# A change to a kernel

A Trainium2 kernel in raw Bass. Each change is traced through the code before it is run; then its result is given, and at the end why.

## The inputs

From the reference program:

~~~python
D_MODEL = 1024
BATCH = 1
SEQ = 512
DEPTH = 1
MEM_LEN = 256
MLA_HEADS = 8
QK_NOPE = 64
QK_ROPE = 32
V_HEAD = 64
Q_LORA = 256
KV_LORA = 256
ROPE_THETA = 10000.0
Q_BLOCK = 128
S5_GROUP_CH = 16
S5_WIDTH = 512
S5_GROUPS = S5_WIDTH // S5_GROUP_CH
S5_STATE = 64
DT_MIN = 1e-3
DT_MAX = 1e-1
XATTN_HEADS = 4
XATTN_HEAD_DIM = 128
N_EXPERTS = 64
TOP_K = 8
N_EXPERT_GROUPS = 8
TOPK_GROUPS = 4
EXPERT_FF = 256
SHARED_FF = 256
ROUTED_SCALE = 2.5
MOE_BLOCK = 128
LN_EPS = 1e-5
RMS_EPS = 1e-6
DEEPNORM_ALPHA = (2.0 * DEPTH) ** 0.25
DEEPNORM_BETA = (8.0 * DEPTH) ** -0.25
IN_SIZES = (Q_LORA, KV_LORA, QK_ROPE, S5_WIDTH, D_MODEL, D_MODEL)
IN_WIDTH = sum(IN_SIZES)
IN_OFFSETS = tuple(int(v) for v in np.cumsum(IN_SIZES)[:-1])
_first_inputs = first_inputs
_narrow_inputs = first_inputs
D_MIX = D_MODEL
D_A = D_MIX // 2
D_B = D_MIX - D_A
HEAD_DIM = 64
H_A = D_A // HEAD_DIM
H_B = D_B // HEAD_DIM
N_KV = 2
GQA = H_B // N_KV
D_KV = N_KV * HEAD_DIM
CHUNK = 128
N_GATES = 3
def setup_inputs(seed=0):
    out = dict(first_inputs(seed))
    for name, value in second_inputs(seed + 1).items():
        if name != "x":
            out[name + "_2"] = value
    return out
def setup_inputs(seed=0):
    import zlib
    import numpy as np
    out = dict(_drawn_inputs(seed))
    spreads = {}
    factors = {}
    for name, (base, spread) in spreads.items():
        noise = np.random.default_rng([zlib.crc32(name.encode()), seed]).standard_normal(out[name].shape)
        drawn = base * np.exp(spread * noise) if base else spread * noise
        out[name] = __import__('jax').numpy.asarray(drawn.astype(out[name].dtype))
    for name, factor in factors.items():
        out[name] = (out[name] * factor).astype(out[name].dtype)
    return out
~~~

## The kernel

This version passes the check below. Parts that the changes do not touch are left out, as marked.

~~~python
from contextlib import ExitStack
import numpy as np
import concourse.bass as bass
from concourse import mybir
F32 = mybir.dt.float32
I32 = mybir.dt.int32
U32 = mybir.dt.uint32
ALU = mybir.AluOpType
ACT = mybir.ActivationFunctionType
AX = mybir.AxisListType.X
P = 128
T = 512
NT = T // P
D = 1024
KD = D // P
NMEM = 256
H1, NOPE, ROPE = 8, 64, 32
XH, XD = 4, 128
NG, NS, NCH = 32, 64, 16
NST = NG * NS // P
NE, TOPK, NGRP, TOPG = 64, 8, 8, 4
CAP = 96
NOV = T * TOPK // CAP
# ... lines 24 to 30 stand in the diff
RSCALE = 2.5
BIG = 1.0e30
MAGIC = 12582912.0
MAGIC12 = 3072.0
TWO_PI_HI = 6.28125
TWO_PI_LO = 0.0019353071795864769
# ... lines 37 to 40 left out
COLS = {}
def _cols():
    at = 0
# ... lines 44 to 47 left out
        COLS[name] = (at, n)
# ... lines 49 to 51 left out
ROWS = ["ln1_g", "ln1_b", "ln2_g", "ln2_b", "ln3_g", "ln3_b", "final", "gmlp_norm", "gate_b", "router_bias"]
NORM = {"hq": 0, "mem": 4, "ln1": 6, "ln2": 10, "h2": 14, "h4": 18, "final": 22}
def _requests():
# ... lines 55 to 58 left out
            n += 1
    r += [(8, 4), (12, 4), (8, 4)]
    for k in (4, 4):
        for _ in range(k):
            r.append((n % 8, 1))
            n += 1
# ... lines 65 to 76 stand in the diff
            assert key not in self.n, key
            self.n[key] = k + 1
# ... lines 79 to 86 stand in the diff
        self.total = len(order)
    def full(self, name, i):
        return self.n[name, i]
    def done(self, name, i):
        return self.read[name, i]
ATT_IN = {2: 9, 5: 10}
ATT_OUT = {0: 6, 1: 7, 2: 8, 5: 9, 8: 10}
def psum_order():
    o = []
    add = lambda name, i, by: o.append((name, i, by))
# ... lines 97 to 200 left out
        add("aT", c, "act")
    add("kcc", 0, "act")
    add("vcc", 0, "act")
    for qt in range(NT):
        add("sc", qt, "dve")
    for i in range(8):
# ... lines 207 to 221 stand in the diff
    for c in range(KD):
        add("h4T", c, "act" if c % 2 else "dve")
    for f in range(FT):
        add("fg", f, "act")
        add("fu", f, "dve")
# ... lines 227 to 264 left out
def host_stream(w):
    f = np.float32
    def a_panel(m, c0, k0=0):
        k = m.shape[0] // P
        return m[:, c0:c0 + P].reshape(k, P, P).transpose(1, 0, 2).reshape(P, k * P)
    def rows(m, k, c0, n):
        return m[k * P:(k + 1) * P, c0:c0 + n]
# ... lines 272 to 279 left out
    half = ROPE // 2
# ... lines 281 to 296 left out
    vs = np.concatenate([c2["vs"], c2["vw"], w2[:, 2304:2328]], 1)
# ... lines 298 to 303 left out
    make = {
        "u": lambda i: a_panel(w_in, 544 + i * P), "hqkv": lambda i: two(w_in, i, 0),
        "krope": lambda i: a_panel(krope, 0), "q": lambda i: pair(qh, i, 4), "kn": lambda i: pair(kn, i, 4),
        "v": lambda i: two(vv, 0, 0), "gm": lambda i: a_panel(w_in, gmla0 + i * P),
        "ym": lambda i: pair(w["w_mla_o"][0], i, 2), "gs": lambda i: a_panel(w_in, gs50 + i * P),
        "glu": lambda i: np.concatenate([a_panel(glu, D + i * P), a_panel(glu, i * P)], 1),
        "mix": lambda i: rows(w["w_out"][0], i, 0, D), "kx": lambda i: a_panel(w["w_xkv"][0], i * P),
        "vx": lambda i: two(w["w_xkv"][0], i, 512), "xq": lambda i: a_panel(w["w_xq"][0], i * P),
        "xa": lambda i: rows(w["w_xo"][0], i, 0, D), "sg": lambda i: a_panel(gu, i * P),
        "su": lambda i: a_panel(gu, FF + i * P), "sd": lambda i: rows(w["w_sh_down"][0], i, 0, D),
        "uv": lambda i: rows(w2, i, 0, D), "zq": lambda i: a_panel(q2, i * P),
# ... lines 315 to 321 stand in the diff
    for n, (what, i, _) in enumerate(PANELS):
        out[n] = make[what](i)
    return out
def host_consts():
    f = np.float32
    i = np.arange(P)
    c = {}
    c["ident"] = np.eye(P, dtype=f)
# ... lines 330 to 344 left out
    at = 0
# ... lines 346 to 350 left out
def host_cols(w):
    f = np.float32
    out = np.zeros((P, COLS["width"]), f)
    def put(name, a):
        at, n = COLS[name]
        out[:, at:at + n] = a
    feat = lambda v: v.reshape(-1, P).T
    put("q_norm_g", feat(w["q_norm_g"][0]))
    put("kv_norm_g", feat(w["kv_norm_g"][0]))
    put("mem_g", feat(w["mem_ln_g"][0]))
    put("mem_b", feat(w["mem_ln_b"][0]))
# ... lines 362 to 368 stand in the diff
    put("log_dt", feat(np.repeat(w["s5_log_dt"][0], NS)))
    put("gmlp_bs", w["gmlp_bs_2"][0].T)
    for n, a in (("pos_k", w["cmp_pos_k_2"][0]), ("pos_v", w["cmp_pos_v_2"][0])):
        put(n, a.reshape(2, 16, 64).transpose(0, 2, 1).reshape(P, 16))
    inv = (f(10000.0) ** (-np.arange(0, ROPE, 2, dtype=f) / f(ROPE))).astype(f)
    fr = np.concatenate([inv, inv])
    sg = np.concatenate([-np.ones(16, f), np.ones(16, f)])
# ... lines 376 to 399 left out
def build(nc, a, out, scratch):
    plan = Plan(psum_order(), 8)
    with ExitStack() as ctx:
        def sb(name, n, dt=F32):
            return ctx.enter_context(nc.sbuf_tensor(name, [P, n], dt))
        def sem(name):
            return ctx.enter_context(nc.semaphore(name))
        bank = [ctx.enter_context(nc.psum_tensor(f"bank{i}", [P, 512], F32)) for i in range(8)]
        def tile(name, i):
            return bank[plan.where[name, i]]
        slab1, slab2, slab3, slab4 = [sb(f"slab{i}", 4096) for i in range(1, 5)]
        slab6, slab7, slab8, slab9 = [sb(f"slab{i}", 2048) for i in range(6, 10)]
        work = sb("work", 6656)
        s5x = sb("s5x", 5120)
# ... lines 414 to 416 left out
        cols = sb("cols_sb", COLS["width"])
# ... lines 418 to 420 left out
        def cst(name):
            at, n = CONST_AT[name]
            return const[:, at:at + n]
        def col(name, i):
            at, _ = COLS[name]
            return cols[:, at + i:at + i + 1]
# ... lines 427 to 429 left out
        def fm(slab, k, at=0):
            return slab[:, at + k * T:at + (k + 1) * T]
        def tm(slab, t):
            return slab[:, t * D:(t + 1) * D]
        ident = cst("ident")
# ... lines 435 to 462 left out
        def probs(v, qt, w=None):
            w = (qt + 1) * P if w is None else w
            at = (v % 2) * 1280 + pofs[qt]
            return work[:, at:at + w]
        def probsT(v):
            at = 2560 + (v % 2) * 2048
            return work[:, at:at + 2048].rearrange("p (k n) -> p k n", k=4)
# ... lines 470 to 525 left out
        q2T = slab6
        kcA = slab7[:, 0:1024].rearrange("p (j n) -> p j n", j=2)
        vcA = slab7[:, 1024:2048].rearrange("p (j n) -> p j n", j=2)
        ksT, kwT = slab8[:, 0:512], slab8[:, 512:1024]
        vsw = slab8[:, 1024:2048].rearrange("p (t n) -> p t n", t=4)
        gates = s5x[:, 800:896].rearrange("p (t n) -> p t n", t=4)
        aT = slab9
        h1k, h1v = s5x[:, 1024:1152].rearrange("p (c n) -> p c n", c=2), s5x[:, 1152:1280].rearrange("p (c n) -> p c n", c=2)
        kcT, vcR = s5x[:, 1280:1344].rearrange("p (j n) -> p j n", j=2), s5x[:, 1344:1472].rearrange("p (j n) -> p j n", j=2)
        scs = s5x[:, 1536:1536 + 1024].rearrange("p (t h n) -> p t h n", t=4, h=8)
# ... lines 536 to 542 stand in the diff
        fsilu = [fm(slab8, 0), fm(slab8, 1)]
        outb = slab1
        nmax, rsum, rinv, fac = sm(4), sm(4), sm(4), sm(4)
        var, rstd = sm(16), sm(16)
        minus_half = sm(8)
        stats = sm(2 * 12)
# ... lines 549 to 554 left out
        psum_full = sem("psum_full")
        act_evac = sem("act_evac")
        dve_evac = sem("dve_evac")
        landed = [sem(f"landed{i}") for i in range(RING)]
        in_x, in_const, in_rows = sem("in_x"), sem("in_const"), sem("in_rows")
        in_s5, in_pos, in_xtok, in_mem, in_ln, in_misc = [sem(f"in_{n}") for n in ("s5", "pos", "xtok", "mem", "ln", "misc")]
        act_step, dve_step, pool_step = sem("act_step"), sem("dve_step"), sem("pool_step")
        var_ready, rstd_ready = sem("var_ready"), sem("rstd_ready")
        sumsq_ready = sem("sumsq_ready")
        norm_ready = sem("norm_ready")
        pool_init, s5_phi, s5_frac = sem("pool_init"), sem("s5_phi"), sem("s5_frac")
        s5_tab, s5_z, s5_x, s5_used, s5_c = sem("s5_tab"), sem("s5_z"), sem("s5_x"), sem("s5_used"), sem("s5_c")
        rope_arg, rope_tab, krope_ready, khat_ready = sem("rope_arg"), sem("rope_tab"), sem("krope_ready"), sem("khat_ready")
        max_ready, probs_ready = sem("max_ready"), sem("probs_ready")
        y_ready, gelu_ready = sem("y_ready"), sem("gelu_ready")
        merged_ready = sem("merged_ready")
        x2_stored, tab_zero = sem("x2_stored"), sem("tab_zero")
        route_mask, route_addr, route_ctrl = sem("route_mask"), sem("route_addr"), sem("route_ctrl")
        ids_sent, ids_back, idx_ready = sem("ids_sent"), sem("ids_back"), sem("idx_ready")
        gathered = [sem("gathered0"), sem("gathered1")]
        gu_landed, dn_landed = [sem("gu_landed0"), sem("gu_landed1")], [sem("dn_landed0"), sem("dn_landed1")]
        y_stored = [sem("y_stored0"), sem("y_stored1")]
        xtr_full, xe_ready, gu_full, silu_ready = sem("xtr_full"), sem("xe_ready"), sem("gu_full"), sem("silu_ready")
        hid_ready, dn_full = sem("hid_ready"), sem("dn_full")
        ye_act, ye_dve = sem("ye_act"), sem("ye_dve")
        ov = {n: sem("ov_" + n) for n in ("gather", "w", "store", "xtr", "xe", "gu", "silu", "hid", "dn", "yact", "ydve", "idx")}
        ygot = [sem(f"ygot{j}") for j in range(8)]
        diag_ready, pe_combined = sem("diag_ready"), sem("pe_combined")
        combined, y_zeroed = sem("combined"), sem("y_zeroed")
        act_ready = sem("act_ready")
# ... lines 585 to 590 stand in the diff
        def uses(n):
            if n < N1:
                return n // RING + 1
            before = len([m for m in range(N1) if m % RING == slot(n)])
            return before + (n - N1) // RING + 1
        panel_at = {(w, i): n for n, (w, i, _) in enumerate(PANELS)}
# ... lines 597 to 601 left out
        def _(sp):
            sp.dma_start(xT[:, :], a["x_fm"]).then_inc(in_x, 16)
            def load_panel(n):
                if n >= RING:
                    if n < N1:
                        key = PANELS[n - RING][2]
                        sp.wait_ge(psum_full, plan.full(*key))
                    elif n - N1 >= RING:
# ... lines 610 to 612 left out
                        else:
                            sp.wait_ge(psum_full, plan.full(*key))
# ... lines 615 to 617 left out
            sp.dma_start(cols[:, :], a["cols"]).then_inc(in_const, 16)
# ... lines 619 to 630 left out
            for b in range(2):
                held = [PANELS[n][2] for n in range(N1 - RING, N1) if 6 * b <= slot(n) < 6 * b + 6]
                sp.wait_ge(psum_full, max(plan.full(*k) for k in held))
# ... lines 634 to 655 left out
            with sp.If(n_ov > 0):
                sp.dma_start(scratch["y"][NE * CAP:, :], a["zeros"].broadcast_to([NOV * CAP, D])).then_inc(y_zeroed, 16)
# ... lines 658 to 678 left out
        def _(pe):
            closed = [0]
            def free(name, i):
                key = plan.before[name, i]
                if key:
                    pe.wait_ge(act_evac if plan.by[key] == "act" else dve_evac, plan.done(*key))
            def close(mm, name, i):
                closed[0] += 1
                assert plan.full(name, i) == closed[0], (name, i, closed)
                mm.then_inc(psum_full, 1)
            def evac(name, i):
                pe.wait_ge(act_evac if plan.by[name, i] == "act" else dve_evac, plan.done(name, i))
# ... lines 691 to 693 left out
            def product(name, i, lhs, rhs, dst=None, new=True, last=True):
                if new:
                    free(name, i)
                dst = tile(name, i)[:, :] if dst is None else dst
                for k in range(len(lhs)):
                    mm = nc.tensor.matmul(dst, lhs[k], rhs[k], start=(k == 0), stop=(k == len(lhs) - 1))
                if last:
                    close(mm, name, i)
                return mm
            def turn(name, i, blocks, parts=P):
                free(name, i)
                for j, x in enumerate(blocks):
                    mm = nc.tensor.transpose(tile(name, i)[0:parts, j * P:(j + 1) * P], x, ident)
                close(mm, name, i)
# ... lines 708 to 714 left out
            def s5_out(i):
                if i % 4 == 0:
                    free("s5y", i // 4)
                pe.wait_ge(s5_x, i + 1)
                r = slice(32 * (i % 4), 32 * (i % 4) + 32)
                dst = tile("s5y", i // 4)[r, :]
                nc.tensor.matmul(dst, c_re[:, i, :], s5xr[i % 2], start=True, stop=False)
                mm = nc.tensor.matmul(dst, c_im[:, i, :], s5xi[i % 2], start=False, stop=True)
                if i % 4 == 3:
# ... lines 724 to 748 stand in the diff
                product("u", i, mcols("u", i, KD), [fm(xT, k) for k in range(KD)])
            for t in range(NT):
                if t == 0:
                    for k in range(4):
                        need("hqkv", k)
                product("hqkv", t, [fm(xT, k)[:, t * P:(t + 1) * P] for k in range(KD)],
# ... lines 755 to 788 left out
            for h in range(H1 + 2):
# ... lines 790 to 800 left out
                        mm = nc.tensor.matmul(dst[:, qt * P:(qt + 1) * P], ident, cst("causal"), start=False, stop=True)
# ... lines 802 to 815 left out
                if 1 <= h <= H1:
                    g = h - 1
                    for qt in range(NT):
                        pe.wait_ge(probs_ready, 4 * g + qt + 1)
# ... lines 820 to 845 left out
            for i in range(8):
                t, half = i // 2, i % 2
# ... lines 848 to 893 left out
            for i in range(8):
                t, half = i // 2, i % 2
# ... lines 896 to 927 left out
            for i in range(8):
                t, half = i // 2, i % 2
# ... lines 930 to 1013 left out
            for i in range(8):
                t, half = i // 2, i % 2
# ... lines 1016 to 1030 left out
                        tile("vs", t)[:, 0:280])
# ... lines 1032 to 1064 left out
                        mm = nc.tensor.matmul(tile("vcc", 0)[32 * i:32 * i + 32, 64 * j:64 * j + 64],
                                              h1v[:, c, 32 * j:32 * j + 32], cmpw2[:, 1, c, :], start=(c == 0), stop=(c == 1))
            close(mm, "vcc", 0)
            evac("kcc", 0)
            for qt in range(NT):
# ... lines 1070 to 1073 left out
                close(mm, "sc", qt)
            for k in range(4):
                need("woa", k)
            evac("aT", 3)
            for i in range(8):
                t, half = i // 2, i % 2
                product("woa", i, [fm(aT, k)[:, t * P:(t + 1) * P] for k in range(4)],
                        [panel("woa", k)[:, half * 512:half * 512 + 512] for k in range(4)])
# ... lines 1082 to 1106 stand in the diff
                    mm = nc.tensor.matmul(tile("sb", 0)[:, t:t + 1], bsq[:, c * T + t * P:c * T + (t + 1) * P],
                                          ones_f[:, 0:1], start=(c == 0), stop=(c == 3))
            close(mm, "sb", 0)
            for i in range(8):
                t, half = i // 2, i % 2
                if i == 0:
                    for k in range(4):
                        need("wob", k)
# ... lines 1115 to 1150 left out
        def _(act):
            def full(name, i):
                act.wait_ge(psum_full, plan.full(name, i))
            def copy(name, i, dst, src, scale=1.0):
                full(name, i)
                nc.scalar.activation(dst, src, ACT.Copy, scale=scale).then_inc(act_evac, 1)
            def s5_tables(i):
# ... lines 1158 to 1165 left out
                nc.scalar.activation(c, c, ACT.Sin, scale=-SIN_SCALE, bias=half_pi).then_inc(s5_tab, 1)
            astep = [0]
            def exp(name, n, m, dst, width, freed):
                act.wait_ge(max_ready, m + 1)
                if freed:
                    full(*freed)
                nc.scalar.activation(dst, tile(name, n)[:, 0:width], ACT.Exp, bias=nmax[:, m % 4:m % 4 + 1],
                                     accum_out=rsum[:, m % 4:m % 4 + 1]).then_inc(act_evac, 1)
            def sum_squares(src, dst, junk):
                nc.scalar.activation(junk, src, ACT.Square, accum_out=dst)
            act.dma_start(rope_k.bitcast(I32), a["positions"].broadcast_to([P, T])).then_inc(in_pos, 16)
# ... lines 1177 to 1179 left out
            nc.scalar.activation(dt, colr("log_dt"), ACT.Exp).then_inc(s5_c, 1)
            act.wait_ge(s5_phi, 1)
            nc.scalar.activation(mag, ardt, ACT.Exp).then_inc(s5_c, 1)
            nc.scalar.activation(sth, phi, ACT.Sin, scale=SIN_SCALE).then_inc(s5_c, 1)
            nc.scalar.activation(absf, phi, ACT.Abs).then_inc(act_step, 1)
            act.wait_ge(act_step, 1)
            nc.scalar.activation(cth, absf, ACT.Sin, scale=-SIN_SCALE, bias=half_pi).then_inc(s5_c, 1)
            astep[0] = 1
            act.wait_ge(rope_arg, 2)
            nc.scalar.activation(rope_q[:, :], rope_q[:, :], ACT.Sin, scale=col("sign", 0)).then_inc(rope_tab, 1)
            nc.scalar.activation(rope_k, rope_k, ACT.Sin, scale=col("sign", 1)).then_inc(rope_tab, 1)
# ... lines 1191 to 1193 left out
            for t in range(NT):
                copy("hqkv", t, hq[:, t, :], tile("hqkv", t)[:, :])
                act.wait_ge(act_evac, plan.done("hqkv", t))
                for b in range(2):
                    nc.scalar.activation(fm(hT, 2 * (t % 2) + b)[:, 0:256], hq[:, t, 256 * b:256 * b + 256], ACT.Square,
                                         accum_out=sumsq[:, 2 * t + b:2 * t + b + 1]).then_inc(sumsq_ready, 1)
# ... lines 1200 to 1208 left out
            for i in range(2):
                dst = khat[64:128, 4 * i * T:4 * (i + 1) * T].rearrange("p (h n) -> p h n", h=4)
                nc.scalar.activation(dst, krope[64:128, :].unsqueeze(1).broadcast_to([64, 4, T]), ACT.Copy).then_inc(khat_ready, 1)
            for c in range(4):
                full("kn", c)
                nc.scalar.activation(fm(khat, 2 * c)[0:64, :], tile("kn", c)[0:64, :], ACT.Copy)
                nc.scalar.activation(fm(khat, 2 * c + 1)[0:64, :], tile("kn", c)[64:128, :], ACT.Copy).then_inc(act_evac, 1)
# ... lines 1216 to 1288 left out
            for h in range(XH + 2):
# ... lines 1290 to 1295 left out
                if 1 <= h <= XH:
                    g = h - 1
                    for qt in (1, 3):
# ... lines 1299 to 1301 left out
                        nc.scalar.activation(probsT(g)[:, 0:2, qt * P:(qt + 1) * P],
                                             tile("xpt", 4 * g + qt)[:, 0:256].rearrange("p (k n) -> p k n", n=P),
                                             ACT.Copy).then_inc(act_evac, 1)
# ... lines 1305 to 1307 left out
            for j in range(2):
                act.dma_start(gb[:, j * D:(j + 1) * D], a["rows"][4 + j:5 + j, :].broadcast_to([P, D])).then_inc(in_ln, 16)
            for c in range(1, KD, 2):
                copy("x2T", c, fm(x2T, c), tile("x2T", c)[:, :])
            for t in range(NT):
                full("lg", t)
                nc.scalar.activation(score[:, 64 * t:64 * t + 64], tile("lg", t)[:, 0:64], ACT.Sigmoid).then_inc(act_evac, 1)
            for c in range(2):
                full("sg", c)
                nc.scalar.activation(shsig[c], tile("sg", c)[:, :], ACT.Silu).then_inc(act_evac, 1)
# ... lines 1318 to 1323 left out
            def silu(b, s_full, n_full, s_ready):
                act.wait_ge(s_full, n_full)
                nc.scalar.activation(gsilu[b], bank[2 + b][:, 0:2 * CAP], ACT.Silu).then_inc(s_ready, 1)
            def y_copy(b, s_full, n_full, s_ready):
                act.wait_ge(s_full, n_full)
                nc.scalar.activation(ye[b][0:CAP, 0:512], bank[5][0:CAP, :], ACT.Copy).then_inc(s_ready, 1)
# ... lines 1330 to 1379 left out
            for j in range(32):
                if j >= 4:
                    act.wait_ge(pe_combined, j - 3)
                nc.scalar.activation(diag[j % 4], ident, ACT.Copy, scale=wk[:, j:j + 1]).then_inc(diag_ready, 1)
            act.wait_ge(combined, 32)
            act.dma_start(wsT, a["gmlp_ws"]).then_inc(in_ln, 16)
            for t in range(NT):
                act.wait_ge(rstd_ready, H2_ROOT[t])
                at = REQUESTS[H2_ROOT[t] - 1][0]
                nc.scalar.activation(tm(hid2, t), tm(x3, t), ACT.Copy, scale=rstd[:, at:at + 1]).then_inc(norm_ready, 1)
# ... lines 1390 to 1392 left out
            act.dma_start(gb[:, 0:512], a["rows"][7:8, 0:512].broadcast_to([P, 512])).then_inc(in_ln, 16)
            act.dma_start(gb[:, D:2 * D], a["rows"][6:7, :].broadcast_to([P, D])).then_inc(in_ln, 16)
            for i in range(8):
                t, half = i // 2, i % 2
                full("uv", i)
                nc.scalar.activation((ug, vg)[half][:, t, :], tile("uv", i)[:, :], ACT.Gelu_apprx_tanh).then_inc(act_evac, 1)
            act.wait_ge(act_evac, plan.done("uv", 7))
            for t in range(NT):
                nc.scalar.activation(slab9[:, 512 * t:512 * t + 512], vg[:, t, :], ACT.Square,
                                     accum_out=sumsq[:, t:t + 1]).then_inc(sumsq_ready, 1)
# ... lines 1403 to 1406 left out
            for t in range(NT):
                full("vs", t)
                nc.scalar.activation(vsw[:, t, :], tile("vs", t)[:, 0:256], ACT.Copy)
                nc.scalar.activation(gates[:, t, :], tile("vs", t)[:, 256:280], ACT.Copy).then_inc(act_evac, 1)
            act.wait_ge(cmp_ready, 1)
            nc.scalar.activation(gates, gates, ACT.Sigmoid).then_inc(act_ready, 1)
            for c in range(4):
                full("ck", c)
                dst = (h1k, h1v)[c // 2][:, c % 2, :].rearrange("p (j n) -> p j n", j=2)[:, :, 0:NC_]
                nc.scalar.activation(dst, tile("ck", c)[:, 0:62].rearrange("p (j n) -> p j n", j=2),
                                     ACT.Gelu_apprx_tanh).then_inc(act_evac, 1)
            act.wait_ge(dve_evac, plan.done("sv", 7))
# ... lines 1419 to 1421 left out
            for j in range(2):
                r = slice(64 * j, 64 * j + 64)
                i = nc.scalar.activation(kcT[r, j, 0:NC_], tile("kcc", 0)[r, 0:NC_], ACT.Copy)
            i.then_inc(act_evac, 1)
            copy("vcc", 0, vcR, tile("vcc", 0)[:, 0:128].rearrange("p (j n) -> p j n", j=2))
            for qt in range(NT):
                act.wait_ge(cmp_exp, qt + 1)
                nc.scalar.activation(scs[:, qt, :, 0:NC_], scs[:, qt, :, 0:NC_], ACT.Exp).then_inc(act_ready, 1)
# ... lines 1430 to 1456 stand in the diff
                full("fg", f)
                if f >= 2:
                    act.wait_ge(dve_evac, plan.done("fu", f - 2))
                nc.scalar.activation(fsilu[f % 2], tile("fg", f)[:, :], ACT.Silu).then_inc(act_evac, 1)
        @block.vector
        def _(dve):
# ... lines 1463 to 1468 left out
            def link(ins):
                dve.wait_ge(dve_step, mark(ins))
            def full(name, i):
                dve.wait_ge(psum_full, plan.full(name, i))
            def ts(out_, in_, s1, s2, op0, op1=ALU.bypass):
                return nc.vector.tensor_scalar(out_, in_, s1, s2, op0, op1)
            def tt(out_, x, y, op):
                return nc.vector.tensor_tensor(out_, x, y, op)
            def stt(out_, x, s, y, op0, op1):
                return nc.vector.scalar_tensor_tensor(out_, x, s, y, op0, op1)
            def copy(name, i, dst, src):
                full(name, i)
                nc.vector.tensor_copy(dst, src).then_inc(dve_evac, 1)
# ... lines 1482 to 1500 left out
            for b, dst in ((0, rope_q[:, :]), (1, rope_k)):
# ... lines 1502 to 1510 left out
                ts(dst, krope, -PI_LIM, None, ALU.max).then_inc(rope_arg, 1)
                dve.wait_ge(rope_arg, b + 1)
            def s5_turns(i):
# ... lines 1514 to 1519 left out
                ts(s5f, s5f, -0.5, 0.5, ALU.max, ALU.min).then_inc(s5_frac, 1)
            def s5_core(i):
# ... lines 1522 to 1530 left out
                tt(zr, tile("s5r", i)[:, :], s, ALU.mult).then_inc(dve_evac, 1)
                full("s5i", i)
                tt(s5wi, tile("s5i", i)[:, :], c, ALU.mult)
                tt(zi, tile("s5i", i)[:, :], s, ALU.mult).then_inc(dve_evac, 1)
                dve.wait_ge(dve_evac, plan.done("s5i", i))
# ... lines 1536 to 1540 left out
            def s5_y(j):
                full("s5y", j)
                stt(fm(yT, j), fm(uT, j), col("s5_d", j), tile("s5y", j)[:, :], ALU.mult, ALU.add).then_inc(dve_evac, 1)
                dve.wait_ge(dve_evac, plan.done("s5y", j))
                nc.vector.tensor_copy(tiny[:, 2:3], tiny[:, 0:1]).then_inc(y_ready, 1)
            def root(src, scale, eps):
                at, w = REQUESTS[asked[0]]
                asked[0] += 1
                ts(var[:, at:at + w], src, scale, eps, ALU.mult, ALU.add).then_inc(var_ready, 1)
# ... lines 1550 to 1630 left out
            def softmax_max(name, i, m, width):
                full(name, i)
                nc.vector.tensor_reduce(nmax[:, m % 4:m % 4 + 1], tile(name, i)[:, 0:width], AX, ALU.max,
                                        negate=True).then_inc(max_ready, 1)
            def softmax_scale(name, i, p, gates_=None):
                dve.wait_ge(act_evac, plan.done(name, i + 3))
                link(nc.vector.reciprocal(rinv, rsum))
                f = rinv
                if gates_ is not None:
                    link(tt(fac, rinv, gates_, ALU.mult))
                    f = fac
                for qt in range(NT):
                    ts(p(qt), p(qt), f[:, qt:qt + 1], None, ALU.mult).then_inc(probs_ready, 1)
            def turned(name, i, g, qt, width, out_name, out_i):
                full(name, i)
                if out_name:
                    full(out_name, out_i)
                k = width // P
                nc.vector.tensor_copy(probsT(g)[:, 0:k, qt * P:(qt + 1) * P],
                                      tile(name, i)[:, 0:width].rearrange("p (k n) -> p k n", n=P)).then_inc(dve_evac, 1)
# ... lines 1651 to 1815 left out
            def hidden(b, s_silu, n_silu, s_ready):
                dve.wait_ge(s_silu, n_silu)
                tt(hid[b], bank[2 + b][:, 2 * CAP:4 * CAP], gsilu[b], ALU.mult).then_inc(s_ready, 1)
            def y_half(b, s_full, n_full, s_ready):
                dve.wait_ge(s_full, n_full)
                nc.vector.tensor_copy(ye[b][0:CAP, 512:1024], bank[6][0:CAP, :]).then_inc(s_ready, 1)
# ... lines 1822 to 1870 left out
            tt(wsT, wsT, cst("keep_ts").unsqueeze(1).broadcast_to([P, 8, P]), ALU.mult).then_inc(ws_masked, 1)
# ... lines 1872 to 1880 left out
            for c, dst, pos in ((0, kcA, colr("pos_k")), (1, vcA, colr("pos_v"))):
# ... lines 1882 to 1888 left out
                i.then_inc(dve_evac, 1)
            dve.wait_ge(act_evac, plan.done("vs", 3))
            tt(gates, gates, gate_b.unsqueeze(1).broadcast_to([P, 4, 24]), ALU.add).then_inc(cmp_ready, 1)
            for h in range(8):
                full("sv", h)
                g = ug[:, :, 64 * h:64 * h + 64]
                stt(g, tile("sv", h)[:, 0:256].rearrange("p (c d) -> p c d", c=4), col("gmlp_bs", h), g,
                    ALU.add, ALU.mult).then_inc(dve_evac, 1)
            n01 = cst("cmp01").rearrange("p (t n) -> p t n", t=4)
            nneg = cneg.rearrange("p (t n) -> p t n", t=4)
            for qt in range(NT):
                full("sc", qt)
                x = scs[:, qt, :, 0:NC_]
                tt(x, tile("sc", qt)[:, 0:256].rearrange("p (h n) -> p h n", h=8)[:, :, 0:NC_],
                   nneg[:, qt:qt + 1, 0:NC_].broadcast_to([P, 8, NC_]), ALU.add).then_inc(dve_evac, 1)
                dve.wait_ge(dve_evac, plan.done("sc", qt))
# ... lines 1905 to 1907 left out
            for qt in range(NT):
                dve.wait_ge(act_ready, 2 + qt)
# ... lines 1910 to 1919 left out
            for i in range(8):
                t, half = i // 2, i % 2
                full("woa", i)
                h_ = slice(half * 512, half * 512 + 512)
                stt(tm(x4, t)[:, h_], tile("woa", i)[:, :], ra[:, t:t + 1], tm(x3, t)[:, h_], ALU.mult, ALU.add).then_inc(dve_evac, 1)
            for qt in range(NT):
# ... lines 1926 to 1941 stand in the diff
            rb, n = root(sumsq[:, 0:4], 1.0 / 512, 1e-6)
            dve.wait_ge(rstd_ready, n)
            for t in range(NT):
                for half in range(2):
                    i = 2 * t + half
                    full("wob", i)
                    x = tm(x4, t)[:, half * 512:half * 512 + 512]
                    stt(x, tile("wob", i)[:, :], rb[:, t:t + 1], x, ALU.mult, ALU.add).then_inc(dve_evac, 1)
                dve.wait_ge(dve_evac, plan.done("wob", 2 * t + 1))
                ask_rms(tm(x4, t), t)
            for t in range(NT):
                r, n = pending[t]
                dve.wait_ge(rstd_ready, n)
                ts(tm(h4, t), tm(x4, t), r, None, ALU.mult).then_inc(norm_ready, 1)
            for c in range(0, KD, 2):
                full("h4T", c)
                ts(fm(h4T, c), tile("h4T", c)[:, :], col("norm_ffn", c), None, ALU.mult).then_inc(dve_evac, 1)
            for f in range(FT):
                full("fu", f)
                dve.wait_ge(act_evac, plan.done("fg", f))
                tt(actf[f], tile("fu", f)[:, :], fsilu[f % 2], ALU.mult).then_inc(dve_evac, 1)
            for half in range(2):
                for t in range(NT):
# ... lines 1965 to 1967 left out
                    tt(x, tile("fd", i)[:, :], x, ALU.add).then_inc(dve_evac, 1)
                    if half == 1:
                        dve.wait_ge(dve_evac, plan.done("fd", i))
# ... lines 1971 to 1973 left out
                        stt(tm(outb, t), tm(x4, t), r, gb[:, D:2 * D], ALU.mult, ALU.mult).then_inc(norm_ready, 1)
            assert asked[0] == len(REQUESTS)
        @block.gpsimd
        def _(pool):
            answered = [0]
            def answer(k=1):
                for _ in range(k):
                    at, w = REQUESTS[answered[0]]
                    answered[0] += 1
                    pool.wait_ge(var_ready, answered[0])
                    nc.gpsimd.tensor_tensor(rstd[:, at:at + w], var[:, at:at + w], minus_half[:, 0:w], ALU.pow).then_inc(rstd_ready, 1)
            psteps = [0]
            def link(ins):
                psteps[0] += 1
                ins.then_inc(pool_step, 1)
                pool.wait_ge(pool_step, psteps[0])
# ... lines 1990 to 1995 left out
            def s5_rotate(i):
# ... lines 1997 to 1999 left out
                if i >= 2:
                    j = i - 2
                    if j % 4 == 3:
                        pool.wait_ge(psum_full, plan.full("s5y", j // 4))
# ... lines 2004 to 2062 left out
            def gather_outputs(rows):
                before = answered[0]
                for j in range(32):
# ... lines 2066 to 2073 left out
                    if j == 23:
                        answer(2)
                asked = answered[0]
                answered[0] = before
                return asked
            with pool.If(n_ov > 0):
                pool.wait_ge(y_zeroed, 16)
                asked = gather_outputs(scratch["y"])
# ... lines 2082 to 2087 stand in the diff
    import concourse.bacc as bacc
    from concourse.bass_utils import run_bass_kernel_spmd
    w = {k: np.asarray(x) for k, x in inputs.items()}
    x = w["x"][0]
    consts = host_consts()
    rows = np.zeros((len(ROWS), D), np.float32)
    for i, n in enumerate(("ln1_g", "ln1_b", "ln2_g", "ln2_b", "ln3_g", "ln3_b")):
        rows[i] = w[n][0]
    rows[6] = w["final_norm_w_2"]
# ... lines 2097 to 2129 left out
~~~

## The check

Each version is built for the chip and then run in the instruction-level simulator with its race detector on. The run must end, and the outputs must be finite and agree with the reference within bounds. A version can fail by a data race, a semaphore race, a deadlock, NaN or inf, wrong values, a read of memory that it has not written, or a refusal by the build. The simulator fills memory that was never written with NaN and refuses most reads of bytes that still belong to an earlier tile. The race detector takes semaphore waits and drains, with what follows from them, as order. Queue order serves between TensorE's matmuls and transposes, except in the row-tile case below; on another engine it does not order a compute instruction's write after an earlier compute instruction's read, whatever the distance. It also counts as data races, when nothing orders them, two engines on one PSUM bank and 32-partition quadrant, reads included; two matmuls from different row tiles of one tiling mode into one bank and quadrant; and two Pool instructions in which different Q7 cores both read or both write the same 16 partitions, the cores being counted from each operand's start partition. A wait on an engine's compute instruction covers its earlier compute instructions. Most reads of SBUF or PSUM bytes last written under another tensor's name are refused, padding included.

## Change 1, to the kernel above

~~~diff
--- before.py
+++ after.py
@@ -24,7 +24,8 @@
 NBLK = NE + NOV
 TABW = 112
 FF = 256
-NV2 = 16
+NW = 8
+NEED_Q = [2, 3, 3, 4, 4]
 NC_ = 31
 FT = 22
 ALPHA = 2.0 ** 0.25
@@ -65,12 +66,14 @@
     return r
 REQUESTS = _requests()
 H2_ROOT = [14, 16, 18, 19]
+OWN_BANKS = {"s5y": (7,), "s2": (0, 1, 2, 3), "pt2": (4, 5), "o2": (6, 7)}
 class Plan:
     def __init__(self, order, banks):
         self.n, self.read, self.by, self.where, self.before = {}, {}, {}, {}, {}
         count = {"act": 0, "dve": 0}
         last = {}
         at = 0
+        turn = {}
         last_s5 = max(k for k, tile in enumerate(order) if tile[0] == "s5y")
         for k, (name, i, by) in enumerate(order):
             key = (name, i)
@@ -79,8 +82,13 @@
             count[by] += 1
             self.read[key] = count[by]
             self.by[key] = by
-            bank = banks - 1 if name == "s5y" else at % (banks if k > last_s5 else banks - 1)
-            at += name != "s5y"
+            if name in OWN_BANKS:
+                pool = OWN_BANKS[name]
+                bank = pool[turn.get(name, 0) % len(pool)]
+                turn[name] = turn.get(name, 0) + 1
+            else:
+                bank = at % (banks if k > last_s5 else banks - 1)
+                at += 1
             self.where[key] = bank
             self.before[key] = last.get(bank)
             last[bank] = key
@@ -207,15 +215,20 @@
         add("woa", i, "dve")
     for qt in range(NT):
         add("pct", qt, "dve")
-    for v in range(NV2 + 2):
-        if v < NV2:
-            for qt in range(NT):
-                add("s2", 4 * v + qt, "act")
-        if 1 <= v <= NV2:
-            for qt in range(NT):
-                add("pt2", 4 * (v - 1) + qt, "act" if qt % 2 else "dve")
-        if v >= 3 and v % 2 == 1:
-            add("o2", (v - 3) // 2, "act")
+    for w in range(NW + 2):
+        if w < NW:
+            for m in range(4):
+                add("s2", 8 * w + m, "dve")
+        if 1 <= w <= NW:
+            add("pt2", 5 * (w - 1), "dve")
+        if w < NW:
+            for m in range(4, 8):
+                add("s2", 8 * w + m, "dve")
+        if 1 <= w <= NW:
+            for m in range(1, 5):
+                add("pt2", 5 * (w - 1) + m, "dve" if m == 2 else "act")
+        if w >= 2 and w % 2 == 1:
+            add("o2", (w - 3) // 2, "act")
     add("sb", 0, "dve")
     for i in range(8):
         add("wob", i, "dve")
@@ -315,7 +328,7 @@
         "kc": lambda i: a_panel(c2[("kc", "vc")[i]], 0), "ksw": lambda i: a_panel(c2[("ks", "kw")[i]], 0),
         "vs": lambda i: two(vs, i, 0, 280), "w1k": lambda i: w1_panel(w["cmp_k_w1_2"][0], i),
         "w1v": lambda i: w1_panel(w["cmp_v_w1_2"][0], i), "woa": lambda i: rows(w["w_o_2"][0], i, 0, D),
-        "wob": lambda i: rows(w["w_o_2"][0], 4 + i, 0, D), "fg": lambda i: a_panel(w["w_gate_2"][0], i * P),
+        "wob": lambda i: np.concatenate([w["w_o_2"][0][512 + 64 * h:576 + 64 * h] for h in (i, i + 4)], 0), "fg": lambda i: a_panel(w["w_gate_2"][0], i * P),
         "fu": lambda i: a_panel(w["w_up_2"][0], i * P),
         "fd": lambda i: two(w["w_down_2"][0], i % 11, 512 * (i // 11)),
     }
@@ -362,7 +375,7 @@
     put("s5_d", feat(w["s5_d"][0]))
     put("norm_mix", feat(w["norm_mix_w_2"][0]))
     put("out_a", feat(w["out_norm_a_w_2"][0]))
-    put("out_b", feat(w["out_norm_b_w_2"][0]))
+    put("out_b", w["out_norm_b_w_2"][0].reshape(2, 4, 64).transpose(0, 2, 1).reshape(P, 4))
     put("norm_ffn", feat(w["norm_ffn_w_2"][0]))
     put("a_re", feat(w["s5_a_re"][0].reshape(-1)))
     put("a_im", feat(w["s5_a_im"][0].reshape(-1)))
@@ -536,7 +549,18 @@
         pcT = s5x[:, 2560:2560 + 1024].rearrange("p (j n) -> p j n", j=2)
         smax_c, ssum_c, fac_c = s5x[:, 900:932], s5x[:, 932:964], s5x[:, 964:996]
         bT = slab7
-        bsq = slab1[:, 2048:4096]
+        bsq = slab9
+        mask4 = s5x[:, 3744:4256]
+        nsa_min, nsa_sum = s5x[:, 4256:4272], s5x[:, 4272:4288]
+        nsa_inv, nsa_fac = s5x[:, 4288:4304], s5x[:, 4304:4320]
+        def tri_at(j, q, k=0):
+            return P * (q * (q + 1) + j * (q + 1) + k)
+        def nsa_p(w, j, q, k0=0, k1=None):
+            at = (w % 2) * 2560
+            return work[:, at + tri_at(j, q, k0):at + tri_at(j, q, q + 1 if k1 is None else k1)]
+        def nsa_pT(w, a, b):
+            return (slab2, slab1)[w % 2][:, a:b]
+        nsa_blocks = [(j, q, k) for q in range(NT) for j in range(2) for k in range(q + 1)]
         x4, h4, h4T = slab4, slab3, slab1
         actf = ([fm(slab2, k) for k in range(8)] + [fm(slab3, k) for k in range(8)]
                 + [fm(slab6, k) for k in range(4)] + [fm(slab7, k) for k in range(2)])
@@ -585,6 +609,8 @@
         ws_masked, vhat_ready = sem("ws_masked"), sem("vhat_ready")
         cmp_ready, cmp_exp = sem("cmp_ready"), sem("cmp_exp")
         ffn_used = sem("ffn_panel_used")
+        mask_ready, exp_ready, fac_ready = sem("mask_ready"), sem("exp_ready"), sem("fac_ready")
+        scaled_dve, scaled_pool, values_done = sem("scaled_dve"), sem("scaled_pool"), sem("values_done")
         out_stored = sem("out_stored")
         def slot(n):
             return (n if n < N1 else n - N1) % RING
@@ -724,25 +750,38 @@
                     close(mm, "s5y", i // 4)
                 else:
                     mm.then_inc(s5_used, 1)
-            def values2(g):
-                j, i = g // 4, g % 4
-                for w in (2 * g, 2 * g + 1):
-                    evac("pt2", 4 * w + 2)
-                    evac("pt2", 4 * w + 3)
-                if g == 0:
-                    evac("vs", 3)
-                    evac("vcc", 0)
-                    evac("pct", 3)
-                free("o2", g)
-                r = slice(64 * (g % 2), 64 * (g % 2) + 64)
-                q = slice(32 * i, 32 * i + 32)
-                nc.tensor.matmul(tile("o2", g)[r, :], vcR[q, j, :], pcT[q, j, :], start=True, stop=False)
-                for br in range(2):
-                    for k in range(NT):
-                        at = 128 * br + 64 * j
-                        mm = nc.tensor.matmul(tile("o2", g)[r, k * P:T], vsw[:, k, at:at + 64],
-                                              probsT(br)[:, k, k * P:T], start=False, stop=(br == 1 and k == NT - 1))
-                close(mm, "o2", g)
+            def nsa_scores(w, m):
+                i, br, q, j = w // 2, w % 2, m // 2, m % 2
+                r = slice(64 * j, 64 * j + 64)
+                product("s2", 8 * w + m, [fm(q2T, i)[r, q * P:(q + 1) * P]], [(ksT, kwT)[br][r, 0:(q + 1) * P]],
+                        tile("s2", 8 * w + m)[:, 0:(q + 1) * P])
+            def nsa_turn(w, m):
+                q = NEED_Q[m] - 1
+                pe.wait_ge(scaled_dve, 6 * w + 2 * min(q, 2) + 2)
+                if q == 3:
+                    pe.wait_ge(scaled_pool, 2 * w + m - 2 if m >= 3 else 2 * w)
+                turn("pt2", 5 * w + m, [nsa_p(w, j, q, k, k + 1) for j, q, k in nsa_blocks[4 * m:4 * m + 4]])
+            def nsa_values(w):
+                i, br = w // 2, w % 2
+                evac("pt2", 5 * w + 2)
+                evac("pt2", 5 * w + 4)
+                dst = tile("o2", i)
+                if br == 0:
+                    free("o2", i)
+                    for j in range(2):
+                        nc.tensor.matmul(dst[64 * j:64 * j + 64, :], vcR[32 * i:32 * i + 32, j, :],
+                                         pcT[32 * i:32 * i + 32, j, :], start=True, stop=False)
+                for q in range(NT):
+                    for k in range(q + 1):
+                        for j in range(2):
+                            at = 128 * br + 64 * j
+                            b = tri_at(j, q, k)
+                            mm = nc.tensor.matmul(dst[64 * j:64 * j + 64, q * P:(q + 1) * P], vsw[:, k, at:at + 64],
+                                                  nsa_pT(w, b, b + P), start=False, stop=(br == 1 and q == NT - 1 and k == q))
+                if br == 0:
+                    mm.then_inc(values_done, 1)
+                else:
+                    close(mm, "o2", i)
             pe.wait_ge(in_x, 16)
             for i in range(4):
                 need("u", i)
@@ -1082,25 +1121,24 @@
             for qt in range(NT):
                 pe.wait_ge(cmp_exp, NT + qt + 1)
                 turn("pct", qt, [scs[:, qt, 4 * j:4 * j + 4, :].rearrange("p h n -> p (h n)") for j in range(2)])
-            for w in range(NV2 + 2):
-                if w < NV2:
-                    g, br = w // 2, w % 2
-                    r = slice(64 * (g // 4), 64 * (g // 4) + 64)
-                    for qt in range(NT):
-                        free("s2", 4 * w + qt)
-                        dst = tile("s2", 4 * w + qt)
-                        nc.tensor.matmul(dst[:, 0:(qt + 1) * P], fm(q2T, g % 4)[r, qt * P:(qt + 1) * P],
-                                         (ksT, kwT)[br][r, 0:(qt + 1) * P], start=True, stop=False)
-                        mm = nc.tensor.matmul(dst[:, qt * P:(qt + 1) * P], ident, cst("causal"), start=False, stop=True)
-                        close(mm, "s2", 4 * w + qt)
-                if 1 <= w <= NV2:
-                    for qt in range(NT):
-                        n = 4 * (w - 1) + qt
-                        pe.wait_ge(probs_ready, 48 + n + 1)
-                        turn("pt2", n, [probs(w - 1, qt)[:, k * P:(k + 1) * P] for k in range(qt + 1)])
-                if w >= 3 and w % 2 == 1:
-                    values2((w - 3) // 2)
-            evac("o2", 7)
+            evac("vs", 3)
+            evac("vcc", 0)
+            evac("pct", 3)
+            for w in range(NW + 2):
+                if w < NW:
+                    for m in range(4):
+                        nsa_scores(w, m)
+                if 1 <= w <= NW:
+                    nsa_turn(w - 1, 0)
+                if w < NW:
+                    for m in range(4, 8):
+                        nsa_scores(w, m)
+                if 1 <= w <= NW:
+                    for m in range(1, 5):
+                        nsa_turn(w - 1, m)
+                if w >= 2:
+                    nsa_values(w - 2)
+            evac("o2", 3)
             free("sb", 0)
             for t in range(NT):
                 for c in range(4):
@@ -1430,27 +1468,33 @@
             for t in range(NT):
                 nc.scalar.activation(vg[:, t, :], ug[:, t, :], ACT.Square,
                                      accum_out=sumsq[:, 4 + t:5 + t]).then_inc(sumsq_ready, 1)
-            for w in range(NV2 + 2):
-                if w < NV2:
-                    for qt in range(NT):
-                        exp("s2", 4 * w + qt, 48 + 4 * w + qt, probs(w, qt), (qt + 1) * P,
-                            ("pt2", 4 * (w - 2) + qt) if w >= 2 else None)
-                if 1 <= w <= NV2:
-                    g = w - 1
-                    for qt in (1, 3):
-                        full("pt2", 4 * g + qt)
-                        if g >= 2:
-                            full("o2", g // 2 - 1)
-                        nc.scalar.activation(probsT(g)[:, 0:qt + 1, qt * P:(qt + 1) * P],
-                                             tile("pt2", 4 * g + qt)[:, 0:(qt + 1) * P].rearrange("p (k n) -> p k n", n=P),
-                                             ACT.Copy).then_inc(act_evac, 1)
-                if w >= 3 and w % 2 == 1:
-                    g = (w - 3) // 2
-                    full("o2", g)
-                    r = slice(64 * (g % 2), 64 * (g % 2) + 64)
-                    nc.scalar.activation(fm(bsq, g // 2)[r, :], tile("o2", g)[r, :], ACT.Square)
-                    nc.scalar.activation(fm(bT, g // 2)[r, :], tile("o2", g)[r, :], ACT.Copy,
-                                         scale=cols[r, COLS["out_b"][0] + g // 2:COLS["out_b"][0] + g // 2 + 1]).then_inc(act_evac, 1)
+            def nsa_exp(w, m):
+                q, j = m // 2, m % 2
+                at = 8 * (w % 2) + m
+                act.wait_ge(dve_evac, plan.done("s2", 8 * w + m))
+                x = nsa_p(w, j, q)
+                nc.scalar.activation(x, x, ACT.Exp, scale=-1.0, bias=nsa_min[:, at:at + 1],
+                                     accum_out=nsa_sum[:, at:at + 1]).then_inc(exp_ready, 1)
+            def nsa_turned(w, m):
+                full("pt2", 5 * w + m)
+                if w >= 2:
+                    if w % 2 == 0:
+                        act.wait_ge(values_done, w // 2)
+                    else:
+                        full("o2", (w - 2) // 2)
+                nc.scalar.activation(nsa_pT(w, 512 * m, 512 * m + 512), tile("pt2", 5 * w + m)[:, :], ACT.Copy).then_inc(act_evac, 1)
+            for w in range(NW + 2):
+                if w < NW:
+                    for m in range(8):
+                        nsa_exp(w, m)
+                if 1 <= w <= NW:
+                    for m in (1, 3, 4):
+                        nsa_turned(w - 1, m)
+                if w >= 2 and w % 2 == 1:
+                    i = (w - 3) // 2
+                    full("o2", i)
+                    nc.scalar.activation(fm(bsq, i), tile("o2", i)[:, :], ACT.Square)
+                    nc.scalar.activation(fm(bT, i), tile("o2", i)[:, :], ACT.Copy, scale=col("out_b", i)).then_inc(act_evac, 1)
             for c in range(1, KD, 2):
                 copy("h4T", c, fm(h4T, c), tile("h4T", c)[:, :], col("norm_ffn", c))
             for f in range(FT):
@@ -1926,16 +1970,54 @@
                 full("pct", qt)
                 nc.vector.tensor_copy(pcT[:, :, qt * P:(qt + 1) * P],
                                       tile("pct", qt)[:, 0:256].rearrange("p (j n) -> p j n", j=2)).then_inc(dve_evac, 1)
-            for w in range(NV2 + 1):
-                if w < NV2:
-                    for qt in range(NT):
-                        softmax_max("s2", 4 * w + qt, 48 + 4 * w + qt, (qt + 1) * P)
-                if 1 <= w <= NV2:
-                    g = w - 1
-                    for qt in (0, 2):
-                        turned("pt2", 4 * g + qt, g, qt, (qt + 1) * P, "o2" if g >= 2 else None, g // 2 - 1)
-                if w < NV2:
-                    softmax_scale("s2", 4 * w, lambda qt: probs(w, qt), gates[:, :, 8 * (1 + w % 2) + w // 2])
+            def nsa_mask(w, m):
+                q, j = m // 2, m % 2
+                at = 8 * (w % 2) + m
+                if w >= 2 and m % 2 == 0:
+                    full("pt2", 5 * (w - 2) + (0, 1, 3, 4)[q])
+                full("s2", 8 * w + m)
+                width = (q + 1) * P
+                nc.vector.tensor_tensor_reduce(nsa_p(w, j, q), tile("s2", 8 * w + m)[:, 0:width], mask4[:, 4 * P - width:4 * P],
+                                               -1.0, 3.0e38, ALU.add, ALU.min, nsa_min[:, at:at + 1]).then_inc(dve_evac, 1)
+            def nsa_factor(w, half):
+                at = 8 * (w % 2) + 4 * half
+                i, br = w // 2, w % 2
+                dve.wait_ge(exp_ready, 8 * w + 4 * half + 4)
+                link(nc.vector.reciprocal(nsa_inv[:, at:at + 4], nsa_sum[:, at:at + 4]))
+                g = gates[:, 2 * half:2 * half + 2, 8 * (1 + br) + i:8 * (1 + br) + i + 5:4]
+                v = lambda x: x[:, at:at + 4].rearrange("p (q j) -> p q j", j=2)
+                return tt(v(nsa_fac), v(nsa_inv), g, ALU.mult)
+            def nsa_scale(w, m):
+                at = 8 * (w % 2) + m
+                x = nsa_p(w, m % 2, m // 2)
+                ts(x, x, nsa_fac[:, at:at + 1], None, ALU.mult).then_inc(scaled_dve, 1)
+            def nsa_turned(w, m):
+                full("pt2", 5 * w + m)
+                if w >= 2:
+                    if w % 2 == 0:
+                        dve.wait_ge(values_done, w // 2)
+                    else:
+                        full("o2", (w - 2) // 2)
+                nc.vector.tensor_copy(nsa_pT(w, 512 * m, 512 * m + 512), tile("pt2", 5 * w + m)[:, :]).then_inc(dve_evac, 1)
+            dve.wait_ge(mask_ready, 1)
+            for w in range(NW + 1):
+                if w < NW:
+                    for m in range(4):
+                        nsa_mask(w, m)
+                if w >= 1:
+                    nsa_factor(w - 1, 1).then_inc(fac_ready, 1)
+                    dve.wait_ge(fac_ready, w)
+                    for m in range(4, 6):
+                        nsa_scale(w - 1, m)
+                    nsa_turned(w - 1, 0)
+                if w < NW:
+                    for m in range(4, 8):
+                        nsa_mask(w, m)
+                    link(nsa_factor(w, 0))
+                    for m in range(4):
+                        nsa_scale(w, m)
+                if w >= 1:
+                    nsa_turned(w - 1, 2)
             full("sb", 0)
             nc.vector.tensor_copy(sumsq[:, 0:4], tile("sb", 0)[:, 0:4]).then_inc(dve_evac, 1)
             dve.wait_ge(dve_evac, plan.done("sb", 0))
@@ -2082,6 +2164,16 @@
             with pool.If(n_ov < 1):
                 gather_outputs(scratch["y"][0:NE * CAP, :])
             answered[0] = asked
+            answer(20 - answered[0])
+            nc.gpsimd.memset(mask4[:, 0:384], 0.0)
+            nc.gpsimd.tensor_copy(mask4[:, 384:512], cst("causal")).then_inc(mask_ready, 1)
+            answer()
+            for w in range(NW):
+                pool.wait_ge(fac_ready, w + 1)
+                for m in (6, 7):
+                    at = 8 * (w % 2) + m
+                    x = nsa_p(w, m % 2, m // 2)
+                    nc.gpsimd.tensor_scalar(x, x, nsa_fac[:, at:at + 1], None, ALU.mult).then_inc(scaled_pool, 1)
             answer(len(REQUESTS) - answered[0])
             assert answered[0] == len(REQUESTS)
 def kernel(**inputs):
~~~

### Trace

1. Hunks in order.
 - Constants: `NV2` goes; `NW = 8` and `NEED_Q` come.
 - `OWN_BANKS` pins s2 to banks 0-3, pt2 to 4-5, o2 to 6-7, s5y to 7.
 - `psum_order` lists s2, pt2 and o2 anew.
 - `wob` panels and the `out_b` column are permuted.
 - Views: `bsq` becomes slab9, `mask4` and the `nsa_*` statistics lie in s5x 3744:4320, `nsa_p` in work 0:5120, `nsa_pT` in slab2/slab1.
 - Six semaphores.
 - PE: `nsa_scores`, `nsa_turn`, `nsa_values`. ACT: `nsa_exp`, `nsa_turned`. DVE: mask, factor, scale, turned. Pool: mask build and two scalings per w.

2. Do the closes match the plan? PE at w=0 closes s2 0-7. At w=1 it closes s2 8-11, pt2 0, s2 12-15, pt2 1-4. At w=3, `nsa_values(1)` has br=1 and closes o2 0, where the plan adds `(3 - 3)//2`. At w=9 it closes o2 3. At even w the values only raise `values_done`, and the plan adds nothing. The orders agree, so the assertion in `close` holds.

3. Evacuation counts. DVE issues masks 0-3, pt2 0 of w-1, masks 4-7, pt2 2. ACT issues pt2 1, 3, 4, then the o2 copy. The plan gives "dve" to s2 and pt2 0, 2 and "act" to the rest, in this order. `nsa_exp` raises `exp_ready` only, so it adds no stray count.

4. Tile geometry. `tri_at(1,3,3)` gives 128·(12+4+3)=2432, so one set ends at 2560 and two at 5120 of work's 6656. `nsa_blocks` runs q, j, k, the same order as `tri_at`. Turn 0 holds q=0 and q=1 j=0; turn 1 holds q=1 j=1 and two blocks of q=2; turn 2 the rest of q=2; turns 3 and 4 hold q=3 for j=0 and j=1. `NEED_Q = [2, 3, 3, 4, 4]` fits.

5. Are scaled values ready for the turn? DVE raises `scaled_dve` for (0, m0-3) to 4, (0, m4-5) to 6, (1, m0-3) to 10. Turn (0,0) waits 4, turns (0,1) and (0,2) wait 6, turn (1,0) waits 10. Pool raises two per w; turn 3 waits 2w+1 (m=6, j=0), turn 4 waits 2w+2. Each wait names its own producer.

6. Reuse of `nsa_p`. At w=2, mask m=0 waits for turn (0,0), m=2 for (0,1), m=4 for (0,3), m=6 for (0,4). q=1 ends in turn 1 and q=2 in turn 2, so the bytes have been read. Those turns waited on the scalings of DVE and Pool, so the in-place scalings are ordered before the overwrite too. The odd m of each pair follows the even m's wait.

7. Statistics columns. `nsa_min` of w=2 overwrites w=0: DVE waited `exp_ready` 8 in `nsa_factor(0, 1)` at loop 1. `nsa_sum` of w=2 is written by ACT after the dve_evac of its mask, which follows the reciprocals of w=0. `nsa_fac` columns 6-7 are read by Pool; the rewrite at loop 3 follows mask (2,6), which waited for turn (0,4) and so for `scaled_pool` 2. Same-engine read-after-write, which the Trainium skill's Vector engine page calls unsafe without a semaphore, is covered by `link(...)` on the reciprocal and on half 0, and by `dve.wait_ge(fac_ready, w)` on half 1.

8. Deadlock? In loop w, DVE's `nsa_turned(w - 1, 0)` stands before masks 4-7. It needs PE turn (w-1,0), which follows scores 0-3. That turn's bank was last held by (w-2,3), copied by ACT in loop w-1. ACT in loop w sits in exp 4-7 until the masks come, and DVE's turned(w-1,0) needs nothing of ACT's loop w. Scores 4-7 need only masks 0-3. Turn (w-1,3) needs ACT's (w-1,1), which comes after exp 7; DVE's last item in the loop is turn (w-1,2), whose bank predecessor is (w-1,0), its own. In loop w+1, mask m=4 needs turn (w-1,3), which then proceeds. No cycle. At w=8 the tails run with no masks.

9. `nsa_pT` reuse. w=2 waits `values_done` 1, raised by `nsa_values(0)` at PE loop 2; w=3 waits o2 0, closed after `nsa_values(1)`; w=6 waits 3, the third even one. `nsa_values` waits pt2 2 on DVE (covering 0) and pt2 4 on ACT (covering 1, 3). Both writers and the reader are ordered.

10. PSUM rules. In o2, the two `start=True` matmuls write partitions 0-63 and 64-127, disjoint quadrants. The Trainium skill's PSUM page says the clear covers only the quadrants written, so neither erases the other. Later products add, since all 512 columns were written. One i uses one 32-row tile; the bank's next i comes after `free`. In s2 a bank holds m and m+4, so j is the same parity and the 64-row tile never differs. Bank against quadrant: each reader waits full, each writer waits evac.

11. Mask arithmetic. `mask4[:, 4 * P - width:4 * P]` puts the causal block last with zeros before it. With -1.0 as a scale, the output is -(s+mask), its min is -max, and `scale=-1.0` with that bias gives exp(s+mask-max). One input is PSUM and one SBUF, which is legal. Whether the builder reads the positional arguments of `tensor_tensor_reduce` so, the Trainium skill does not say; they suit this meaning. Pool's `tensor_scalar` omits op1; its default is unseen, and both its operands are in SBUF.

12. Pool's place. `answer(20 - answered[0])` reaches request 20, then `answer()` gives 21. The 4-wide requests follow H2's 19: number 20, then one for `ra`, then `rb`. DVE takes `ra` before `woa`, hence before `dve.wait_ge(mask_ready, 1)`; Pool does not need DVE's loop to reach it. `rb` comes after the loop on both sides. The memset is covered by the wait on the copy.

13. Values. The gate slice `8(1+br)+i : +5 : 4` picks heads i and i+4; its largest stop is 24. The shape is [P,2,2], matching (q j). o2 i holds those heads in the two halves; `wob` concatenates rows of i and i+4, and `out_b` as (j, d, i) matches. `bsq` is summed whole, so order is free.

14. First writes to old space. `bsq` on slab9 replaces aT only after o2 0 closed, behind all woa matmuls. slab1 and slab2 are first written after pt2 turns, which wait on `scaled_dve`, past DVE's woa and ACT's squares of vg. Whether hidden views put live data in s5x 3744:4320 or in slab1/slab2 cannot be seen; the printed s5x views end at 3584.

15. Weighing. No printed line opens a race, cycle or wrong index. The riskiest new access is Pool's in-place scaling of q=3 beside PE and DVE; it is closed by `pe.wait_ge(scaled_pool, ...)` and the mask's wait on turn 4. What remains is the unseen call forms and the s5x overlap. The forecast is a pass.

Verdict before the run: it passes the check (chance of passing: 77 in 100).

### Result

The version passed the check. It also gave the right result on a Trainium2 chip.

## Why change 1 passed

A near version deadlocked:

~~~text
DeadlockException: Deadlock detected!
simulate(): machine quiescent with 40 timeline(s) still parked — deadlock:
  core 0 I-2581: parked on SemWait { wait: SyncWait { sync_type: semaphore, id: 130, ant_name: Some("norm_ready"), wait_mode: sem_ge_imm, wait_value: Some(18), wait_reg: None }, receive_overhead_ns: 12 }
  core 0 I-323: parked on SemWait { wait: SyncWait { sync_type: semaphore, id: 100, ant_name: Some("psum_full"), wait_mode: sem_ge_imm, wait_value: Some(292), wait_reg: None }, receive_overhead_ns: 0 }
[cut]
~~~

From that version to this one:

~~~diff
--- before.py
+++ after.py
@@ -778,5 +778,5 @@
                             b = tri_at(j, q, k)
                             mm = nc.tensor.matmul(dst[64 * j:64 * j + 64, q * P:(q + 1) * P], vsw[:, k, at:at + 64],
-                                                  nsa_pT(w, b, b + P), start=False, stop=(br == 1 and k == q))
+                                                  nsa_pT(w, b, b + P), start=False, stop=(br == 1 and q == NT - 1 and k == q))
                 if br == 0:
                     mm.then_inc(values_done, 1)
@@ -2165,8 +2165,8 @@
                 gather_outputs(scratch["y"][0:NE * CAP, :])
             answered[0] = asked
-            pool.wait_ge(act_ready, 1)
+            answer(20 - answered[0])
             nc.gpsimd.memset(mask4[:, 0:384], 0.0)
             nc.gpsimd.tensor_copy(mask4[:, 384:512], cst("causal")).then_inc(mask_ready, 1)
-            answer(21 - answered[0])
+            answer()
             for w in range(NW):
                 pool.wait_ge(fac_ready, w + 1)
~~~

The easy break was Pool's place in the queue. ACT waits `act.wait_ge(rstd_ready, H2_ROOT[t])`, with `H2_ROOT = [14, 16, 18, 19]`, before each `hid2` normalisation, and only Pool's `answer` raises `rstd_ready`. The first `act_ready` increment, on the `gates` Sigmoid, stands later in ACT's queue.

The near version put `pool.wait_ge(act_ready, 1)` ahead of `answer(21 - answered[0])`. With any H2 request still unanswered, Pool waits for ACT and ACT waits for Pool. The message shows a wait on `norm_ready` 18; `NORM` starts "h2" at 14, so 18 is likely the fourth `hid2` tile, which needs answer 19. The `psum_full` 292 wait is likely downstream. The printed list is cut and shows no Pool wait.

`answer(20 - answered[0])` removes the wait and pays those requests first. The mask is then built before answer 21, and DVE meets `mask_ready` only after `woa`. The rule, that a queue parked on a wait issues nothing behind it, follows from the code and agrees with the message.

What earlier use of the `mask4` bytes the removed wait was meant to cover is not printed.

The trace in hindsight. The forecast was right. Step 12 decided it: it placed answers 20 and 21 around the mask build and saw that Pool does not need DVE's new loop. It did not spell out that H2's answers must precede anything from the ACT work behind them. Steps 5 to 9 close the new loop's reuse and order, and their counts hold on recount. Step 12 rested on left-out `ask` lines for requests 20 and `ra`; step 14 on unseen views of s5x, slab1 and slab2; step 11 on the call forms of `tensor_tensor_reduce` and `tensor_scalar`. The pass settles these for this version: the calls build and give the right values, and no overlap was reported. The chip's right result is separate evidence for the values.

To carry over. When work is added to a queue that also answers other engines' requests, check that each new wait ahead of an answer can be met without that answer, by following the producer's queue back to its own waits.
